# A change to a kernel

A Trainium2 kernel in Tile for eight cores. Each change is traced through the code before it is run; then its result is given, and at the end why.

## The inputs

From the reference program:

~~~python
D_MODEL = 2048
BATCH = 1
SEQ = 256
DEPTH = 2
CHUNK = 64
EPS = 1e-6
A_BLOCK = 128
A_GROUPS = 4
A_WIDTH = D_MODEL // 2
A_GROUP_DIM = A_WIDTH // A_GROUPS
B_WINDOWS = (2, 4, 8, 16)
B_GROUPS = len(B_WINDOWS)
B_WIDTH = D_MODEL // 2
B_GROUP_DIM = B_WIDTH // B_GROUPS
EVEN_IN = 2 * A_WIDTH + B_WIDTH
EVEN_MIX = A_WIDTH + B_WIDTH
C_HEADS = 16
C_HEAD_DIM = 128
C_WIDTH = C_HEADS * C_HEAD_DIM
Q_BLOCK = 128
ODD_IN = 3 * C_WIDTH + C_HEADS
D_FF = 5632
CONV_WIDTH = 3
N_EVEN = (DEPTH + 1) // 2
N_ODD = DEPTH // 2
kernel_name = 'hybrid_gmlp_pool_fox_encoder'
_drawn_inputs = setup_float32
def setup_float32(seed: int = 0) -> dict:
    key = jax.random.key(0)
    ks = jax.random.split(key, 20)
    f32 = jnp.float32
    def nrm(k, shape, scale):
        return jax.random.normal(k, shape, f32) * scale
    return {
        'x': nrm(ks[0], (BATCH, SEQ, D_MODEL), 1.0),
        'norm_mix_g': 1.0 + nrm(ks[1], (DEPTH, D_MODEL), 0.05),
        'norm_ffn_g': 1.0 + nrm(ks[2], (DEPTH, D_MODEL), 0.05),
        'final_norm_g': 1.0 + nrm(ks[3], (D_MODEL,), 0.05),
        'w_in_even': nrm(ks[4], (N_EVEN, D_MODEL, EVEN_IN), D_MODEL ** -0.5),
        'ln_v_g': 1.0 + nrm(ks[5], (N_EVEN, A_GROUPS, A_GROUP_DIM), 0.05),
        'ln_v_b': nrm(ks[6], (N_EVEN, A_GROUPS, A_GROUP_DIM), 0.02),
        'w_spatial': nrm(ks[7], (N_EVEN, A_GROUPS, A_BLOCK, A_BLOCK), A_BLOCK ** -0.5),
        'b_spatial': 1.0 + nrm(ks[8], (N_EVEN, A_GROUPS, A_BLOCK), 0.1),
        'w_pool': nrm(ks[9], (N_EVEN, B_GROUPS, B_GROUP_DIM, B_GROUP_DIM), B_GROUP_DIM ** -0.5),
        'pool_scale': 1.0 + nrm(ks[10], (N_EVEN, B_WIDTH), 0.1),
        'w_out_even': nrm(ks[11], (N_EVEN, EVEN_MIX, D_MODEL), EVEN_MIX ** -0.5),
        'w_in_odd': nrm(ks[12], (N_ODD, D_MODEL, ODD_IN), D_MODEL ** -0.5),
        'b_forget': jax.random.uniform(ks[13], (N_ODD, C_HEADS), f32, 1.0, 5.0),
        'w_out_odd': nrm(ks[14], (N_ODD, C_WIDTH, D_MODEL), C_WIDTH ** -0.5),
        'w_up': nrm(ks[15], (DEPTH, D_MODEL, 2 * D_FF), D_MODEL ** -0.5),
        'conv_w': nrm(ks[16], (DEPTH, CONV_WIDTH, 2 * D_FF), CONV_WIDTH ** -0.5),
        'conv_b': nrm(ks[17], (DEPTH, 2 * D_FF), 0.02),
        'w_down': nrm(ks[18], (DEPTH, D_FF, D_MODEL), D_FF ** -0.5),
    }
def setup_float32(seed=0):
    import zlib
    import numpy as np
    out = dict(_drawn_inputs(seed))
    spreads = {}
    factors = {'ln_v_g': 3.074, 'ln_v_b': 7.312, 'conv_b': 3.409}
    for name, (base, spread) in spreads.items():
        noise = np.random.default_rng([zlib.crc32(name.encode()), seed]).standard_normal(out[name].shape)
        drawn = base * np.exp(spread * noise) if base else spread * noise
        out[name] = __import__('jax').numpy.asarray(drawn.astype(out[name].dtype))
    for name, factor in factors.items():
        out[name] = (out[name] * factor).astype(out[name].dtype)
    return out
def setup_inputs():
    return {k: jnp.asarray(v).astype(jnp.bfloat16) for k, v in setup_float32(0).items()}
~~~

## The kernel

This version passes the check below.

~~~python
import numpy as np
import ml_dtypes
from concourse import mybir
import concourse.bass as bass
bf = mybir.dt.bfloat16
f32 = mybir.dt.float32
AF = mybir.ActivationFunctionType
ALU = mybir.AluOpType
AX = mybir.AxisListType
ET = mybir.EngineType
GROUPS = [list(range(8))]
D, KB, T = 2048, 16, 128
FF, FC = 5632, 704
EPS = 1e-6
WINDOWS = (2, 4, 8, 16)
def input_shard_spec():
    ab = ("core_a", "core_b")
    al = ("core_a", "core_b", "hbm")
    return {
        "w_spatial": (None, ab, None, None),
        "b_spatial": (None, ab, None),
        "ln_v_g": (None, ab, None),
        "ln_v_b": (None, ab, None),
        "w_pool": (None, ab, None, None),
        "pool_scale": (None, ab),
        "w_out_odd": (None, al, None),
        "w_down": (None, al, None),
    }
def _tables():
    b16 = ml_dtypes.bfloat16
    k = np.arange(128)
    ident = np.eye(128)
    neg_u = -(k[:, None] <= k[None, :]).astype(np.float64)
    neg_1 = -np.ones((128, 128))
    mask = np.where(k[None, :] > k[:, None], -1e30, 0.0)
    m32 = np.arange(32)
    sel = [((k[:, None] % 16 == m32[None, :] % 16) & (m32[None, :] // 16 == c)) for c in range(2)]
    oh = np.zeros((128, 4, 128))
    for n in range(4):
        for c in range(2):
            for j in range(4):
                oh[n * 8 + c * 4 + j, n, (k // 32 == j) & ((k % 32) // 16 == c)] = 1
    const = np.concatenate([neg_u, neg_1, mask], axis=1).astype(b16)
    sel = np.concatenate(sel, axis=1).astype(b16)
    oh = oh.reshape(128, 512)[0:32].astype(b16)
    e = ((k[:, None] % 16 == k[None, :] % 16) / D).astype(np.float32)
    tab = np.zeros((8, 128, 5, 128), b16)
    for core in range(8):
        if core % 2 == 0:
            tab[core, :, 0] = ident
            continue
        w = WINDOWS[core // 2]
        s, t = k[:, None], k[None, :]
        cnt = np.minimum(k + 1, w)
        inside = ((s <= t) & (s > t - w)).astype(np.float64)
        b0 = inside / cnt - ident
        hi = b0.astype(b16)
        tab[core, :, 1] = hi
        tab[core, :, 2] = b0 - hi.astype(np.float64)
        tab[core, :, 3] = inside / w - ident
        tab[core, :, 4] = (s - 128 > t - w) / w
    return ident.astype(b16), const, sel, oh, e, tab
def kernel(tc, ins, outs):
    from contextlib import ExitStack
    with ExitStack() as st:
        _body(tc, tc.nc, ins, outs[0], st)
def _sync_dep(tc, frm, to, why):
    tc.add_manual_dep(frm.ins, to.ins.name, mybir.DependencyInfo(mybir.DependencyClass.Sync, mybir.DependencyReason.DATA), reason=why)
class _Side:
    def __init__(self, gen):
        self.gen, self.ready, self.done, self.result = gen, 0.0, False, None
    def step(self, weave):
        try:
            cost, wait = next(self.gen)
            weave.t += cost
            self.ready = weave.t + wait
        except StopIteration as e:
            self.done, self.result = True, e.value
class _Weave:
    def __init__(self):
        self.t, self.sides, self.later, self.seq = 0.0, [], [], 0
    def start(self, gen):
        s = _Side(gen)
        s.step(self)
        self.sides.append(s)
        return s
    def at(self, delay, fn):
        self.seq += 1
        self.later.append((self.t + delay, self.seq, fn))
        self.later.sort(key=lambda e: e[:2])
    def _run_later(self, limit):
        while self.later and self.later[0][0] <= limit:
            self.later.pop(0)[2]()
    def flush(self):
        self._run_later(float("inf"))
    def tick(self, cost):
        self.t += cost
        while True:
            due = [s for s in self.sides if not s.done and s.ready <= self.t]
            s = min(due, key=lambda s: s.ready) if due else None
            self._run_later(min(self.t, s.ready) if s else self.t)
            if s is None:
                break
            s.step(self)
        self.sides = [s for s in self.sides if not s.done]
    def finish(self, side):
        while not side.done:
            self.t = max(self.t, side.ready)
            self._run_later(self.t)
            side.step(self)
        return side.result
def _body(tc, nc, ins, out, st):
    pid = nc.sync.partition_id()
    gpid = nc.gpsimd.partition_id()
    ident_np, const_np, sel_np, oh_np, e_np, tab_np = _tables()
    sel_d = nc.inline_tensor(sel_np, name="tab_sel")
    oh_d = nc.inline_tensor(oh_np, name="tab_oh")
    ident_d = nc.inline_tensor(ident_np, name="tab_ident")
    const_d = nc.inline_tensor(const_np, name="tab_const")
    e_d = nc.inline_tensor(e_np, name="tab_e")
    tab_d = nc.inline_tensor(tab_np, name="tab_core")
    wp = st.enter_context(tc.sbuf_pool(name="weights", bufs=1))
    ap_ = st.enter_context(tc.sbuf_pool(name="acts", bufs=1))
    sc = st.enter_context(tc.sbuf_pool(name="scratch", bufs=2))
    ps_mm = st.enter_context(tc.psum_pool(name="ps_mm", bufs=4))
    ps_tr = st.enter_context(tc.psum_pool(name="ps_tr", bufs=3))
    ps_f = st.enter_context(tc.psum_pool(name="ps_f", bufs=1))
    wz = ap_.tile([128, 512], bf, name="wz")
    nc.vector.memset(wz[:], 0.0)
    def warm(n):
        f = ps_f.tile([128, 512], f32, name="fold")
        for _ in range(n):
            nc.tensor.matmul(f[:], wz[:, 0:128], wz[:], start=True, stop=True)
    def mm_tile():
        return ps_mm.tile([128, 512], f32, name="mm")
    def tr_tile():
        return ps_tr.tile([128, 4, 128], bf, name="tr")
    x = ins["x"]
    W = _Weave()
    big = []
    limit = [4000]
    def load(dst, src, kb, after=None):
        i = nc.sync.dma_start(out=dst, in_=src)
        acc = 0
        for j, k in reversed(big):
            acc += k
            if acc >= limit[0]:
                _sync_dep(tc, i, j, "load window")
                break
        if gate[0] is not None:
            _sync_dep(tc, i, gate[0], "load gate")
        big.append((i, kb))
        return i
    gate = [None]
    xin = [sc.tile([128, D], bf, name=f"xin{n}", tag="psum_out") for n in range(2)]
    idt = ap_.tile([128, 128], bf, name="idt")
    ident = idt[:]
    g0row = ap_.tile([16, 128], bf, name="g0row")
    nc.gpsimd.dma_start(out=idt[:], in_=ident_d[:, :])
    nc.scalar.dma_start(out=xin[0][:, 0:1024], in_=x[0, 0:128, 0:1024])
    nc.scalar.dma_start(out=xin[0][:, 1024:2048], in_=x[0, 0:128, 1024:2048])
    nc.scalar.dma_start(out=g0row[:], in_=ins["norm_mix_g"][0].rearrange("(k p) -> k p", p=128))
    nc.scalar.preload_act_table_set("gelu_and_others")
    wsr = ap_.tile([128, 128], bf, name="wsr")
    bsr = ap_.tile([128, 1], bf, name="bsr")
    craw = ap_.tile([8, 2, 704], bf, name="craw")
    for v in range(2):
        nc.gpsimd.dma_start(out=craw[0:6, v, :], in_=ins["conv_w"].rearrange("l j c -> j l c")[:, :, bass.ds(gpid * FC + v * FF, FC)])
        nc.gpsimd.dma_start(out=craw[6:8, v, :], in_=ins["conv_b"][:, bass.ds(gpid * FC + v * FF, FC)])
    grow = ap_.tile([32, 256], bf, name="grow")
    nc.gpsimd.dma_start(out=grow[0:16, :], in_=ins["norm_ffn_g"].rearrange("l (r f) -> (l r) f", f=256))
    nc.gpsimd.dma_start(out=grow[16:24, :], in_=ins["norm_mix_g"][1].rearrange("(r f) -> r f", f=256))
    nc.gpsimd.dma_start(out=grow[24:32, :], in_=ins["final_norm_g"].rearrange("(r f) -> r f", f=256))
    wie = ins["w_in_even"][0].rearrange("(k p) n -> p k n", p=128)
    lng = ap_.tile([128, 256], bf, name="lng")
    lnb = ap_.tile([128, 256], bf, name="lnb")
    win = {}
    for c, base in (("v", (pid // 2) * 256 + 1024), ("u", (pid // 2) * 256 + (pid % 2) * 2048)):
        win[c] = []
        for q in range(2):
            w = wp.tile([128, 8, 256], bf, name=f"win{c}{q}")
            load(w[:], wie[:, 8 * q:8 * q + 8, bass.ds(base, 256)], 512)
            win[c].append(w)
            if c == "u" and q == 0:
                load(lng[:], ins["ln_v_g"][0, 0].partition_broadcast(128), 64)
                load(lnb[:], ins["ln_v_b"][0, 0].partition_broadcast(128), 64)
                load(wsr[:], ins["w_spatial"][0, 0], 32)
                with nc.allow_non_contiguous_dma(reason="128 biases"):
                    load(bsr[:], ins["b_spatial"][0].rearrange("o p -> p o"), 16)
    tab = ap_.tile([128, 5, 128], bf, name="tab")
    tab_src = tab_d[bass.ds(pid, 1)].squeeze(0)
    load(tab[:, 0:3, :], tab_src[:, 0:3, :], 96)
    load(xin[1][:], x[0, 128:256, :], 512)
    wpl = ap_.tile([128, 2, 256], bf, name="wpl")
    load(wpl[:], ins["w_pool"][0, 0].rearrange("(c p) o -> p c o", p=128), 128)
    pscr = ap_.tile([128, 256], bf, name="pscr")
    load(pscr[:], ins["pool_scale"][0].partition_broadcast(128), 64)
    wo_e = [wp.tile([128, D], bf, name=f"woe{i}") for i in range(2)]
    for i in range(2):
        load(wo_e[i][:].rearrange("p (k f) -> p k f", k=2), ins["w_out_even"][0][bass.ds((pid // 2) * 256 + (pid % 2) * 1024, 256), i * 1024:i * 1024 + 1024].rearrange("(k p) f -> p k f", p=128), 512)
    load(tab[:, 3:5, :], tab_src[:, 3:5, :], 64)
    xob = sc.tile([128, D], bf, name="xob", tag="ag", bufs=1)
    for n in range(2):
        load(xob[32 * n:32 * n + 16, :], x[0, bass.ds(pid * 16 + n * 128, 16), :], 64)
    selt = ap_.tile([128, 64], bf, name="selt")
    load(selt[:], sel_d[:, :], 32)
    sel = [selt[:, 0:32], selt[:, 32:64]]
    em = ap_.tile([128, 128], f32, name="em")
    load(em[:], e_d[:, :], 64)
    oht = ap_.tile([32, 512], bf, name="oht")
    load(oht[:], oh_d[:, :], 16)
    onehot = oht[:].rearrange("p (n m) -> p n m", n=4)
    ct = ap_.tile([128, const_np.shape[1]], bf, name="ct")
    neg_u1 = ct[:, 0:256]
    neg_u = ct[:, 0:128]
    cmask = ct[:, 256:384]
    bfr = ap_.tile([128, 2], bf, name="bfr")
    gn = ap_.tile([128, 4, 256], bf, name="gn")
    G_FFN0, G_FFN1, G_MIX1, G_FINAL = range(4)
    limit[0] = 880
    def load_up(l, ch, t):
        src = ins["w_up"][l].rearrange("(k p) n -> p k n", p=128)
        o, wd, nk = ((0, 256, 8), (256, 448, 4))[ch]
        t[ch] = [[], []]
        for q in range(16 // nk):
            for v in range(2):
                w = wp.tile([128, nk, wd], bf, name=f"up{ch}{v}_{q}")
                load(w[:], src[:, q * nk:q * nk + nk, bass.ds(pid * FC + v * FF + o, wd)], 128 * nk * wd * 2 // 1024)
                t[ch][v].append(w)
                yield
    def up_w(t, v, m, k, width=128):
        ch, o = (0, m * 128) if m < 2 else (1, (m - 2) * 128)
        nk = 8 if ch == 0 else 4
        return t[ch][v][k // nk][:, k % nk, o:o + width]
    def down_tile(l, i):
        alias = ["winv0", "winv1", "winu0", "winu1", "woe0", "woe1"]
        w = wp.tile([128, D], bf, name=f"dn{l}_{i}", tag=f"dn{i}" if l == 0 else alias[i])
        if i == 5:
            nc.vector.memset(w[0:64, 0:1024], 0.0)
            nc.vector.memset(w[0:64, 1024:2048], 0.0)
        return w
    pads = {0: down_tile(0, 5)}
    def load_down(l, tiles):
        for i in range(6):
            w = pads[l] if i == 5 else down_tile(l, i)
            if i < 5:
                load(w[:], ins["w_down"][l, i * 128:i * 128 + 128, :], 512)
            else:
                load(w[64:128, :], ins["w_down"][l, 640:704, :], 256)
            tiles.append(w)
            yield
    def load_in_odd():
        src = ins["w_in_odd"][0].rearrange("(k p) n -> p k n", p=128)
        tiles = {}
        wf = wp.tile([128, KB, 2], bf, name="wiof")
        with nc.allow_non_contiguous_dma(reason="two forget columns"):
            load(wf[:], src[:, :, bass.ds(pid * 2 + 3 * 2048, 2)], 64)
        for s in (2, 0, 1):
            tiles[s] = []
            for q in range(2):
                w = wp.tile([128, 8, 256], bf, name=f"wio{s}_{q}")
                load(w[:], src[:, 8 * q:8 * q + 8, bass.ds(pid * 256 + s * 2048, 256)], 512)
                tiles[s].append(w)
        tiles['f'] = wf
        return tiles
    up, dn = {0: {}, 1: {}}, {0: [], 1: []}
    mhalf = ap_.tile([128, 1], f32, name="mhalf")
    nc.vector.memset(mhalf[:], -0.5)
    def rstd_of(dst, src, scale, eps=EPS):
        v = sc.tile([128, 1], f32, name="rs_v")
        nc.vector.tensor_scalar(v[:], src, scale, eps, ALU.mult, ALU.add)
        nc.gpsimd.tensor_tensor(dst, v[:], mhalf[:], ALU.pow)
    hts = {}
    def new_ht(n):
        h = sc.tile([128, KB, T + 2], bf, name="ht", bufs=3)
        if n == 0:
            nc.vector.memset(h[:, :, 0:2], 0.0)
        else:
            nc.vector.tensor_copy(h[:, :, 0:2], hts[0][:, :, T:T + 2])
        hts[n] = h
        return h
    xres = [ap_.tile([128, 256], f32, name=f"xres{n}") for n in range(2)]
    wst = ap_.tile([128, 128], bf, name="wst")
    bs = ap_.tile([128, 1], f32, name="bs")
    wps = ap_.tile([128, 2, 256], bf, name="wps")
    bfg = ap_.tile([128, 2], f32, name="bfg")
    cc = ap_.tile([128, 11, 8], f32, name="cc")
    gt0 = ap_.tile([128, KB], f32, name="gt0")
    def setup_even():
        t1 = tr_tile()
        nc.tensor.transpose(t1[:, 0, :], wsr[:], ident)
        nc.vector.tensor_copy(wst[:], t1[:, 0, :])
        nc.vector.memset(wst[64:128, 0:64], 0.0)
        nc.vector.tensor_copy(bs[:], bsr[:])
    def setup_wps():
        nc.vector.tensor_tensor(wps[:], wpl[:], pscr[:].unsqueeze(1).to_broadcast([128, 2, 256]), ALU.mult)
    def own_rows(m, n):
        for c in range(2):
            for j in range(4):
                o = c * 1024 + j * 256
                nc.tensor.matmul(m[32 * j:32 * j + 32, 0:256], sel[c][32 * n:32 * n + 16, :], xob[32 * n:32 * n + 16, o:o + 256], start=c == 0, stop=c == 1, tile_position=(32 * n, 32 * j), skip_group_check=True)
        nc.vector.tensor_copy(xres[n][:], m[:, 0:256])
    def gains(m, i):
        nc.tensor.matmul(m[:, 256:512], onehot[0:32, i, :], grow[:], start=True, stop=True)
        nc.vector.tensor_copy(gn[:, i, :], m[:, 256:512])
    def setup_late(part):
        if part < 2:
            m = mm_tile()
            own_rows(m, part)
            if part == 0:
                gains(m, G_FFN0)
        else:
            for i in (G_MIX1, G_FFN1, G_FINAL):
                gains(mm_tile(), i)
    def setup_conv():
        t2 = tr_tile()
        t2v = t2[:].rearrange("p a b -> p (a b)")
        for m in range(5):
            nc.tensor.transpose(t2v[:, 16 * m:16 * m + 8], craw[:, 0, m * 128:m * 128 + 128], ident[0:8, 0:8])
            nc.tensor.transpose(t2v[:, 16 * m + 8:16 * m + 16], craw[:, 1, m * 128:m * 128 + 128], ident[0:8, 0:8])
        nc.tensor.transpose(t2v[0:64, 80:88], craw[:, 0, 640:704], ident[0:8, 0:8])
        nc.tensor.transpose(t2v[64:128, 80:88], craw[:, 1, 640:704], ident[0:8, 0:8])
        nc.vector.tensor_copy(cc[:].rearrange("p a b -> p (a b)"), t2v[:, 0:88])
    delay = [0.0]
    def exchange(n, p_t, gi, last=False, slack=0.0, sent=None):
        r = sc.tile([128, D], bf, name="rcv", tag="rcv", bufs=1)
        with tc.collective(replica_groups=GROUPS, shared_outs=[r[:]], sems=1, stream=f"fold{n}") as col:
            (rs_,) = col.sems
            inc = col.remote_dma_broadcast_einops(r[:], p_t[:], remote_sem=rs_, rearrange="R (S p) f -> S (R p) f")
            col.wait_inc(rs_, inc, acquire=[r[:]])
        yield 0.0, 3.0 + delay[0] + slack
        f = ps_f.tile([128, 512], f32, name="fold")
        for c in range(2):
            for j in range(4):
                o = c * 1024 + j * 256
                nc.tensor.matmul(f[32 * j:32 * j + 32, 0:256], sel[c], r[:, o:o + 256], start=c == 0, stop=c == 1, tile_position=(0, 32 * j), skip_group_check=True)
        xr = xres[n]
        nc.vector.tensor_tensor(xr[:], f[:, 0:256], xr[:], ALU.add)
        junk = sc.tile([128, 256], bf, name="junk2", bufs=1)
        ssq = sc.tile([128, 1], f32, name="ssq2")
        nc.vector.scalar_tensor_tensor(junk[:], xr[:], 1.0, xr[:], ALU.mult, ALU.mult, accum_out=ssq[:])
        xg = sc.tile([128, 256], f32, name="xg", bufs=1)
        nc.vector.tensor_tensor(xg[:], xr[:], gn[:, gi, :], ALU.mult)
        yield 0.4, 0.9 + slack
        nc.tensor.matmul(f[:, 256:257], em[:], ssq[:], start=True, stop=True, skip_group_check=True)
        rs = sc.tile([128, 1], f32, name="rs2")
        rstd_of(rs[:], f[:, 256:257], 1.0)
        yield 0.2, 0.8 + slack
        h = sc.tile([32, 1024], bf, name="hsend", bufs=1)
        for j in range(4):
            dst, src, sca = h[:, 256 * j:256 * j + 256], xg[32 * j:32 * j + 32, :], rs[32 * j:32 * j + 32]
            if j % 2 == 0:
                done = nc.scalar.activation(dst, src, AF.Copy, scale=sca)
            else:
                nc.vector.tensor_scalar(dst, src, sca, None, ALU.mult)
        a = sc.tile([128, D], bf, name="ag", bufs=1)
        with tc.collective(replica_groups=GROUPS, shared_outs=[a[:]], sems=1, stream=f"norm{n}") as col:
            (rs_,) = col.sems
            inc = col.remote_dma_broadcast_einops(a[:], h[:], remote_sem=rs_, repeat="R (c p) f -> S (R p) (c f)", sizes={"c": 2})
            col.wait_inc(rs_, inc, acquire=[a[:]])
        if sent is not None:
            sent(done)
        if last:
            nc.sync.dma_start(out=out[0, n * 128:n * 128 + 128, :], in_=a[:])
            return None
        yield 0.0, 3.0 + delay[0] + slack
        ht = new_ht(n)
        for b in range(4):
            t = tr_tile()
            for i in range(4):
                kk = 4 * b + i
                nc.tensor.transpose(t[:, i, :], a[:, kk * 128:kk * 128 + 128], ident)
            dst = ht[:, 4 * b:4 * b + 4, 2:T + 2]
            if b % 2 == 0:
                nc.vector.tensor_copy(dst, t[:])
            else:
                nc.scalar.activation(dst, t[:], AF.Copy)
            yield 0.3, 0.3
        return ht
    evac = [None]
    def rows(tiles):
        return lambda k, o: tiles[k][:, o:o + 512]
    def out_proj(lhs, rhs, table=None, between=None):
        p_t = sc.tile([128, D], bf, name="psum_out", tag="psum_out")
        nk = len(lhs)
        body = max(nk - 2, 1) if nk > 2 else nk - 1
        if table is not None:
            W.at(1.9 if nk > 2 else 0.0, lambda: nc.scalar.preload_act_table_set(table))
        for pair in range(2):
            if pair == 1:
                W.flush()
                if between is not None:
                    between()
            ms = [mm_tile() for _ in range(2)]
            for ks in [range(body)] + [(k,) for k in range(body, nk)]:
                for i in range(2):
                    o = (2 * pair + i) * 512
                    for k in ks:
                        row = lhs[k].get() if isinstance(lhs[k], Block) else lhs[k]
                        nc.tensor.matmul(ms[i][:], row, rhs(k, o), start=k == 0, stop=k == nk - 1)
                        W.tick(0.265)
                    if ks[-1] == nk - 1:
                        if i == 0:
                            nc.vector.tensor_copy(p_t[:, o:o + 512], ms[i][:])
                        else:
                            evac[0] = nc.scalar.activation(p_t[:, o:o + 512], ms[i][:], AF.Copy)
        return p_t
    class Even:
        p_keep = {}
        def __init__(self, n):
            self.n = n
        def norm(self):
            junk = sc.tile([128, D], bf, name="junk", tag="rcv", bufs=1)
            ssq = sc.tile([128, 1], f32, name="ssq")
            nc.scalar.activation(junk[:], xin[self.n][:], AF.Square, accum_out=ssq[:])
            self.ssq = ssq
        def rstd(self):
            self.rs = sc.tile([128, 1], f32, name="rsx")
            rstd_of(self.rs[:], self.ssq[:], 1.0 / D)
        def xt(self, parts=(0, 1, 2, 3)):
            n = self.n
            if parts[0] == 0:
                self.ht = sc.tile([128, KB, T + 2], bf, name="ht", bufs=3)
            for b in parts:
                t = tr_tile()
                for i in range(4):
                    kk = 4 * b + i
                    nc.tensor.transpose(t[:, i, :], xin[n][:, kk * 128:kk * 128 + 128], ident)
                nc.vector.tensor_tensor(self.ht[:, 4 * b:4 * b + 4, 2:T + 2], t[:], gt0[:, 4 * b:4 * b + 4].unsqueeze(2).to_broadcast([128, 4, 128]), ALU.mult)
                W.tick(0.3)
        def mm(self, c, quarters=(0, 1, 2, 3)):
            if quarters[0] == 0:
                self.m = mm_tile()
            for q in quarters:
                for k in range(4 * q, 4 * q + 4):
                    nc.tensor.matmul(self.m[:, 0:256], self.ht[:, k, 2:T + 2], win[c][k // 8][:, k % 8, :], start=k == 0, stop=k == KB - 1)
                W.tick(0.53)
        def v(self):
            zv = sc.tile([128, 256], f32, name="zv", bufs=1)
            nc.scalar.activation(zv[:], self.m[:, 0:256], AF.Gelu, scale=self.rs[:])
            bst = sc.tile([128, 6], f32, name="bst")
            nc.vector.bn_stats(bst[:], zv[:])
            mv = sc.tile([128, 2], f32, name="mv")
            nc.vector.bn_aggr(mv[:], bst[:])
            vn = sc.tile([128, 256], f32, name="vn", bufs=1)
            rs = sc.tile([128, 1], f32, name="rsv")
            rstd_of(rs[:], mv[:, 1:2], 1.0)
            nc.vector.scalar_tensor_tensor(vn[:], zv[:], mv[:, 0:1], lng[:], ALU.subtract, ALU.mult)
            self.vl = sc.tile([128, 256], bf, name="vl")
            nc.vector.scalar_tensor_tensor(self.vl[:], vn[:], rs[:], lnb[:], ALU.mult, ALU.add)
        def u(self):
            pt = sc.tile([128, 256], bf, name="ptok")
            self.p_keep[self.n] = pt
            nc.scalar.activation(pt[:], self.m[:, 0:256], AF.Copy, scale=self.rs[:])
            self.ut = sc.tile([128, 256], bf, name="ut")
            nc.scalar.activation(self.ut[:], self.m[:, 0:256], AF.Gelu, scale=self.rs[:])
        def gate(self):
            g = mm_tile()
            nc.tensor.matmul(g[:, 0:256], wst[:], self.vl[:], start=True, stop=True)
            self.ya = sc.tile([128, 256], bf, name="ya")
            nc.vector.scalar_tensor_tensor(self.ya[:], g[:, 0:256], bs[:], self.ut[:], ALU.add, ALU.mult)
            W.tick(0.15)
        def pool(self):
            n = self.n
            d = mm_tile()
            bands = [(0, 1), (0, 2)] if n == 0 else [(1, 3), (0, 4)]
            for i in range(2):
                for a, (src, b) in enumerate(bands):
                    nc.tensor.matmul(d[:, i * 128:i * 128 + 128], self.p_keep[src][:, i * 128:i * 128 + 128], tab[:, b, :], start=a == 0, stop=a == 1)
            self.d = sc.tile([128, 2, 128], bf, name="dpool")
            nc.scalar.activation(self.d[:].rearrange("p a b -> p (a b)"), d[:, 0:256], AF.Copy)
            W.tick(0.27)
        def combine(self):
            y = mm_tile()
            for i in range(2):
                cs = slice(i * 128, i * 128 + 128)
                for a in range(2):
                    nc.tensor.matmul(y[:, cs], wps[:, a, cs], self.d[:, a, :], start=a == 0, stop=False)
                nc.tensor.matmul(y[:, cs], self.ya[:, cs], tab[:, 0, :], start=False, stop=True)
            self.yt = sc.tile([128, 2, 128], bf, name="yt")
            nc.vector.tensor_copy(self.yt[:].rearrange("p a b -> p (a b)"), y[:, 0:256])
            W.tick(0.4)
        def project(self, between=None):
            def half(k, o):
                c = k * 1024 + o % 1024
                return wo_e[o // 1024][:, c:c + 512]
            return out_proj([self.yt[:, 0, :], self.yt[:, 1, :]], half, between=between)
    act5 = [[ap_.tile([128, 128], bf, name=f"act5_{l}_{n}") for n in range(2)] for l in range(2)]
    for l in range(2):
        for n in range(2):
            nc.vector.memset(act5[l][n][0:64, :], 0.0)
    class Block:
        def __init__(self, ap):
            self.ap, self.done = ap, False
        def get(self):
            if not self.done:
                W.flush()
            assert self.done
            return self.ap
    def conv(dst, psum, l, m, then):
        tap = lambda j: cc[:, m, 2 * j + l:2 * j + l + 1]
        mid = {}
        def first():
            mid["c1"] = sc.tile([128, 128], f32, name="cv1", bufs=3)
            nc.scalar.activation(mid["c1"][:], psum[:, 2:130], AF.Identity, scale=tap(2), bias=tap(3))
        def second():
            mid["c2"] = sc.tile([128, 128], f32, name="cv2", bufs=3)
            nc.vector.scalar_tensor_tensor(mid["c2"][:], psum[:, 1:129], tap(1), mid["c1"][:], ALU.mult, ALU.add)
        def third():
            nc.vector.scalar_tensor_tensor(dst, psum[:, 0:128], tap(0), mid["c2"][:], ALU.mult, ALU.add)
        for delay, fn in ((0.1, first), (0.55, second), (0.95, third), *((1.35 + 0.3 * i, f) for i, f in enumerate(then))):
            W.at(delay, fn)
    def ffn_up(l, n, ht, blocks):
        lhs = []
        for m in blocks:
            if m < 5:
                cg = sc.tile([128, 128], f32, name="cg", bufs=3)
                cvv = sc.tile([128, 128], bf, name="cvv", bufs=3)
                sg = sc.tile([128, 128], bf, name="sg", bufs=3)
                ac = sc.tile([128, 128], bf, name=f"act{m}")
                blk = Block(ac[:])
                def silu(sg=sg, cg=cg):
                    nc.scalar.activation(sg[:], cg[:], AF.Silu)
                def mult(sg=sg, cvv=cvv, blk=blk):
                    nc.vector.tensor_tensor(blk.ap, sg[:], cvv[:], ALU.mult)
                    blk.done = True
                for half, (dst, then) in enumerate(((cg, silu), (cvv, mult))):
                    m_t = mm_tile()
                    for k in range(KB):
                        nc.tensor.matmul(m_t[:, 0:130], up_w(up[l], half, m, k), ht[:, k, :], start=k == 0, stop=k == KB - 1)
                        if k % 4 == 3:
                            W.tick(0.27)
                    conv(dst[:], m_t[:, 0:130], l, 2 * m + half, (then,))
            else:
                m_t = mm_tile()
                for k in range(KB):
                    for half in range(2):
                        nc.tensor.matmul(m_t[64 * half:64 * half + 64, 0:130], up_w(up[l], half, m, k, 64), ht[:, k, :], start=k == 0, stop=k == KB - 1, tile_position=(0, 64 * half), skip_group_check=True)
                    if k % 4 == 3:
                        W.tick(0.27)
                cg = sc.tile([128, 128], f32, name="cg", bufs=3)
                sg = sc.tile([128, 128], f32, name="sg5", bufs=1)
                blk = Block(act5[l][n][:])
                def silu5(sg=sg, cg=cg):
                    nc.scalar.activation(sg[64:128, :], cg[0:64, :], AF.Silu)
                def mult5(sg=sg, cg=cg, blk=blk):
                    nc.vector.tensor_tensor(blk.ap[64:128, :], sg[64:128, :], cg[64:128, :], ALU.mult)
                    blk.done = True
                conv(cg[:], m_t[:, 0:130], l, 10, (silu5, mult5))
            lhs.append(blk)
        return lhs
    kv = {}
    def odd(n, ht):
        mv = mm_tile()
        for k in range(KB):
            nc.tensor.matmul(mv[:, 0:2], ht[:, k, 2:T + 2], wio['f'][:, k, :], start=k == 0, stop=k == KB - 1)
        W.tick(0.6)
        z = sc.tile([128, 2], f32, name="fz")
        nc.vector.tensor_tensor(z[:], mv[:, 0:2], bfg[:], ALU.add)
        e = sc.tile([128, 2], f32, name="fe")
        nc.vector.tensor_scalar(e[:], z[:], -1.0, None, ALU.mult)
        nc.vector.tensor_tensor(e[:], z[:], e[:], ALU.min)
        nc.scalar.activation(e[:], e[:], AF.Exp)
        l1 = sc.tile([128, 2], f32, name="fl")
        nc.scalar.activation(l1[:], e[:], AF.Ln, bias=1.0)
        lf = sc.tile([128, 2], f32, name="flf")
        nc.vector.scalar_tensor_tensor(lf[:], z[:], 0.0, l1[:], ALU.min, ALU.subtract)
        hi = sc.tile([128, 2, 128], bf, name="lhi")
        nc.vector.tensor_copy(hi[:], lf[:].unsqueeze(2).to_broadcast([128, 2, 128]))
        lo = sc.tile([128, 2, 128], bf, name="llo")
        nc.vector.tensor_tensor(lo[:], lf[:].unsqueeze(2).to_broadcast([128, 2, 128]), hi[:], ALU.subtract)
        m2 = mm_tile()
        for k in range(KB):
            nc.tensor.matmul(m2[:, 0:256], ht[:, k, 2:T + 2], wio[2][k // 8][:, k % 8, :], start=k == 0, stop=k == KB - 1)
            if k % 4 == 3:
                W.tick(0.53)
        vt = sc.tile([128, 2, 128], bf, name="vt")
        nc.scalar.activation(vt[:].rearrange("p a b -> p (a b)"), m2[:, 0:256], AF.Copy)
        qt = sc.tile([128, 2, 128], bf, name="qt")
        kt = sc.tile([128, 2, 128], bf, name="kt")
        kv[n] = (kt, vt, hi, lo)
        kl = 128 * (n + 1)
        ss = []
        def qk(a, b):
            m1 = mm_tile()
            for k in range(KB):
                nc.tensor.matmul(m1[:, 0:128], wio[b][k // 8][:, k % 8, a * 128:a * 128 + 128], ht[:, k, 2:T + 2], start=k == 0, stop=k == KB - 1)
                if k % 4 == 3:
                    W.tick(0.27)
            if b == 0:
                nc.scalar.activation(qt[:, a, :], m1[:, 0:128], AF.Copy, scale=128.0 ** -0.5)
            else:
                nc.vector.tensor_copy(kt[:, a, :], m1[:, 0:128])
        qk(0, 0)
        qk(0, 1)
        qk(1, 0)
        ss.append(logits(n, 0, qt, hi, lo))
        soft = [softmax(ss[0], kl)]
        next(soft[0])
        qk(1, 1)
        ss.append(logits(n, 1, qt, hi, lo))
        soft.append(softmax(ss[1], kl))
        pbs = [next(g) for g in soft[:1]]
        next(soft[1])
        pbs.append(next(soft[1]))
        W.tick(1.5)
        att = []
        pts = []
        for h in range(2):
            t = tr_tile()
            for b in range(n + 1):
                nc.tensor.transpose(t[:, b, :], pbs[h][:, b * 128:b * 128 + 128], ident)
            ptt = sc.tile([128, 2, 128], bf, name="ptt")
            if h == 0:
                nc.vector.tensor_copy(ptt[:, 0:n + 1, :], t[:, 0:n + 1, :])
            else:
                nc.scalar.activation(ptt[:, 0:n + 1, :], t[:, 0:n + 1, :], AF.Copy)
            pts.append(ptt)
        for h in range(2):
            o = mm_tile()
            for b in range(n + 1):
                nc.tensor.matmul(o[:, 0:128], kv[b][1][:, h, :], pts[h][:, b, :], start=b == 0, stop=b == n)
            at = sc.tile([128, 128], bf, name=f"att{h}")
            if h == 0:
                nc.vector.tensor_copy(at[:], o[:, 0:128])
            else:
                nc.scalar.activation(at[:], o[:, 0:128], AF.Copy)
            att.append(at[:])
            W.tick(0.5)
        return out_proj(att, rows(wo_o), "silu_and_others" if n == 1 else None)
    def logits(n, a, qt, hi, lo):
        s = mm_tile()
        for b in range(n + 1):
            nc.tensor.matmul(s[:, b * 128:b * 128 + 128], qt[:, a, :], kv[b][0][:, a, :], start=b == 0, stop=False, skip_group_check=True)
        if n == 1:
            for x_ in kv[0][2:]:
                nc.tensor.matmul(s[:, 0:256], x_[:, a, :], neg_u1, start=False, stop=False, skip_group_check=True)
        dg = s[:, n * 128:n * 128 + 128]
        for x_ in (hi, lo):
            nc.tensor.matmul(dg, x_[:, a, :], neg_u, start=False, stop=False, skip_group_check=True)
        nc.tensor.matmul(dg, ident, cmask, start=False, stop=True, skip_group_check=True)
        W.tick(0.4)
        return s
    def softmax(s, kl):
        mx = sc.tile([128, 1], f32, name="mx")
        nc.vector.reduce_max(mx[:], s[:, 0:kl], axis=AX.X)
        nc.vector.tensor_scalar(mx[:], mx[:], -1.0, None, ALU.mult)
        pe = sc.tile([128, 256], f32, name="pe", bufs=2)
        sm = sc.tile([128, 1], f32, name="smx")
        nc.scalar.activation(pe[:, 0:kl], s[:, 0:kl], AF.Exp, bias=mx[:], accum_out=sm[:])
        yield
        nc.vector.reciprocal(sm[:], sm[:])
        pb = sc.tile([128, 256], bf, name="pb")
        nc.vector.tensor_scalar(pb[:, 0:kl], pe[:, 0:kl], sm[:], None, ALU.mult)
        yield pb
    def program():
        warm(7)
        t0 = tr_tile()
        nc.tensor.transpose(t0[:, 0, 0:KB], g0row[:], ident[0:16, 0:16])
        nc.vector.tensor_copy(gt0[:], t0[:, 0, 0:KB])
        e0, e1 = Even(0), Even(1)
        def some(gen, k):
            for _ in range(k):
                next(gen, None)
        upA0, upB0 = load_up(0, 0, up[0]), load_up(0, 1, up[0])
        def rest():
            some(upB0, 9)
            some(load_down(0, dn[0]), 9)
            load(ct[:], const_d[:, :], 100)
            load(bfr[:], ins["b_forget"][0, bass.ds(pid * 2, 2)].partition_broadcast(128), 8)
            wio.update(load_in_odd())
            for i in range(2):
                wo_o.append(wp.tile([128, D], bf, name=f"woo{i}"))
                load(wo_o[i][:], ins["w_out_odd"][0, i * 128:i * 128 + 128, :], 512)
        e0.norm()
        e0.xt((0, 1, 2))
        e0.mm("v", (0,))
        e0.xt((3,))
        e0.rstd()
        e0.mm("v", (1, 2, 3))
        e0.v()
        warm(4)
        e0.mm("u", (0, 1))
        setup_even()
        warm(4)
        e0.mm("u", (2, 3))
        e0.u()
        warm(2)
        e0.gate()
        e0.pool()
        setup_wps()
        e1.xt((0,))
        e0.combine()
        e1.norm()
        e1.xt((1, 2, 3))
        e1.rstd()
        e1.mm("v")
        e1.v()
        def between():
            e1.mm("u")
            e1.u()
        x0 = W.start(exchange(0, e0.project(between), G_FFN0))
        some(upA0, 4)
        setup_late(0)
        e1.gate()
        nc.scalar.preload_act_table_set("silu_and_others")
        e1.pool()
        setup_late(1)
        e1.combine()
        W.tick(0.3)
        x1 = W.start(exchange(1, e1.project(), G_FFN0))
        rest()
        setup_conv()
        setup_late(2)
        delay[0] = 1.0
        A = (0, 1)
        h0 = W.finish(x0)
        pads[1] = down_tile(1, 5)
        a0 = ffn_up(0, 0, h0, A)
        h1 = W.finish(x1)
        a1 = ffn_up(0, 1, h1, A)
        upA1, upB1, dn1 = load_up(1, 0, up[1]), load_up(1, 1, up[1]), load_down(1, dn[1])
        def gated(instr, *counts):
            gate[0] = instr
            for gen, k in zip((upA1, upB1, dn1), counts):
                some(gen, k)
            gate[0] = None
        a0 += ffn_up(0, 0, h0, (2, 3, 4, 5))
        a1 += ffn_up(0, 1, h1, (2,))
        x0 = W.start(exchange(0, out_proj(a0, rows(dn[0])), G_MIX1, slack=0.2, sent=lambda i: gated(i, 2, 0, 0)))
        gated(evac[0], 2, 0, 0)
        a1 += ffn_up(0, 1, h1, (3, 4, 5))
        x1 = W.start(exchange(1, out_proj(a1, rows(dn[0]), "natural_log_exp_and_others"), G_MIX1, sent=lambda i: gated(i, 0, 2, 0)))
        gated(evac[0], 0, 3, 0)
        nc.vector.tensor_copy(bfg[:], bfr[:])
        h0 = W.finish(x0)
        y0 = W.start(exchange(0, odd(0, h0), G_FFN1, sent=lambda i: gated(i, 0, 0, 2)))
        gated(evac[0], 0, 3, 1)
        h1 = W.finish(x1)
        y1 = W.start(exchange(1, odd(1, h1), G_FFN1, slack=0.7))
        gated(evac[0], 0, 0, 9)
        h0 = W.finish(y0)
        a0 = ffn_up(1, 0, h0, (0, 1, 2, 3, 4, 5))
        x0 = W.start(exchange(0, out_proj(a0, rows(dn[1])), G_FINAL, True, slack=0.7))
        h1 = W.finish(y1)
        a1 = ffn_up(1, 1, h1, (0, 1, 2, 3, 4, 5))
        x1 = W.start(exchange(1, out_proj(a1, rows(dn[1])), G_FINAL, True))
        W.finish(x0)
        W.finish(x1)
    wio, wo_o = {}, []
    with tc.manual_schedule(engines={ET.PE, ET.Activation, ET.DVE}):
        program()
~~~

## The check

Each version is built for the chip and then run in the instruction-level simulator with its race detector on. The run must end, and the outputs must be finite and agree with the reference within bounds. A version can fail by a data race, a semaphore race, a deadlock, NaN or inf, wrong values, a read of memory that it has not written, or a refusal by the build. The simulator fills memory that was never written with NaN and refuses most reads of bytes that still belong to an earlier tile. Tile gives a tile its slot at its first write; tiles of one tag take their slots in the order in which the code first writes them, while other ready work may be reordered; a deadlock over slots is found when the kernel is built. The race detector takes semaphore waits and drains, with what follows from them, as order. Queue order serves between TensorE's matmuls and transposes, except in the row-tile case below; on another engine it does not order a compute instruction's write after an earlier compute instruction's read, whatever the distance. It also counts as data races, when nothing orders them, two engines on one PSUM bank and 32-partition quadrant, reads included; two matmuls from different row tiles of one tiling mode into one bank and quadrant; and two Pool instructions in which different Q7 cores both read or both write the same 16 partitions, the cores being counted from each operand's start partition. A wait on an engine's compute instruction covers its earlier compute instructions. Most reads of SBUF or PSUM bytes last written under another tensor's name are refused, padding included.

## Change 1, to the kernel above

~~~diff
--- before.py
+++ after.py
@@ -105,9 +105,10 @@
         self.sides = [s for s in self.sides if not s.done]
     def finish(self, side):
         while not side.done:
-            self.t = max(self.t, side.ready)
+            s = min((s for s in self.sides if not s.done), key=lambda s: s.ready)
+            self.t = max(self.t, s.ready)
             self._run_later(self.t)
-            side.step(self)
+            s.step(self)
         return side.result
 def _body(tc, nc, ins, out, st):
     pid = nc.sync.partition_id()
@@ -181,6 +182,8 @@
             w = wp.tile([128, 8, 256], bf, name=f"win{c}{q}")
             load(w[:], wie[:, 8 * q:8 * q + 8, bass.ds(base, 256)], 512)
             win[c].append(w)
+            if c == "v" and q == 1:
+                load(xin[1][:], x[0, 128:256, :], 512)
             if c == "u" and q == 0:
                 load(lng[:], ins["ln_v_g"][0, 0].partition_broadcast(128), 64)
                 load(lnb[:], ins["ln_v_b"][0, 0].partition_broadcast(128), 64)
@@ -190,7 +193,6 @@
     tab = ap_.tile([128, 5, 128], bf, name="tab")
     tab_src = tab_d[bass.ds(pid, 1)].squeeze(0)
     load(tab[:, 0:3, :], tab_src[:, 0:3, :], 96)
-    load(xin[1][:], x[0, 128:256, :], 512)
     wpl = ap_.tile([128, 2, 256], bf, name="wpl")
     load(wpl[:], ins["w_pool"][0, 0].rearrange("(c p) o -> p c o", p=128), 128)
     pscr = ap_.tile([128, 256], bf, name="pscr")
@@ -222,8 +224,11 @@
         src = ins["w_up"][l].rearrange("(k p) n -> p k n", p=128)
         o, wd, nk = ((0, 256, 8), (256, 448, 4))[ch]
         t[ch] = [[], []]
-        for q in range(16 // nk):
-            for v in range(2):
+        order = [(q, v) for q in range(16 // nk) for v in range(2)]
+        if ch == 1:
+            order.sort(key=lambda e: e[1])
+        for q, v in order:
+            if True:
                 w = wp.tile([128, nk, wd], bf, name=f"up{ch}{v}_{q}")
                 load(w[:], src[:, q * nk:q * nk + nk, bass.ds(pid * FC + v * FF + o, wd)], 128 * nk * wd * 2 // 1024)
                 t[ch][v].append(w)
@@ -510,21 +515,22 @@
             nc.vector.scalar_tensor_tensor(dst, psum[:, 0:128], tap(0), mid["c2"][:], ALU.mult, ALU.add)
         for delay, fn in ((0.1, first), (0.55, second), (0.95, third), *((1.35 + 0.3 * i, f) for i, f in enumerate(then))):
             W.at(delay, fn)
-    def ffn_up(l, n, ht, blocks):
-        lhs = []
-        for m in blocks:
+    def ffn_up(l, n, ht, items):
+        for item in items:
+            m, halves = item if isinstance(item, tuple) else (item, None)
             if m < 5:
-                cg = sc.tile([128, 128], f32, name="cg", bufs=3)
-                cvv = sc.tile([128, 128], bf, name="cvv", bufs=3)
-                sg = sc.tile([128, 128], bf, name="sg", bufs=3)
-                ac = sc.tile([128, 128], bf, name=f"act{m}")
-                blk = Block(ac[:])
-                def silu(sg=sg, cg=cg):
-                    nc.scalar.activation(sg[:], cg[:], AF.Silu)
-                def mult(sg=sg, cvv=cvv, blk=blk):
-                    nc.vector.tensor_tensor(blk.ap, sg[:], cvv[:], ALU.mult)
-                    blk.done = True
-                for half, (dst, then) in enumerate(((cg, silu), (cvv, mult))):
+                for half in (0, 1) if halves is None else (halves,):
+                    if half == 0:
+                        dst = sc.tile([128, 128], f32, name="cg", bufs=3)
+                        sg = sgs[n, m] = sc.tile([128, 128], bf, name="sg", bufs=8)
+                        def then(sg=sg, cg=dst):
+                            nc.scalar.activation(sg[:], cg[:], AF.Silu)
+                    else:
+                        dst = sc.tile([128, 128], bf, name="cvv", bufs=3)
+                        blk = blocks[n, m] = Block(sc.tile([128, 128], bf, name=f"act{m}")[:])
+                        def then(sg=sgs[n, m], cvv=dst, blk=blk):
+                            nc.vector.tensor_tensor(blk.ap, sg[:], cvv[:], ALU.mult)
+                            blk.done = True
                     m_t = mm_tile()
                     for k in range(KB):
                         nc.tensor.matmul(m_t[:, 0:130], up_w(up[l], half, m, k), ht[:, k, :], start=k == 0, stop=k == KB - 1)
@@ -540,15 +546,16 @@
                         W.tick(0.27)
                 cg = sc.tile([128, 128], f32, name="cg", bufs=3)
                 sg = sc.tile([128, 128], f32, name="sg5", bufs=1)
-                blk = Block(act5[l][n][:])
+                blk = blocks[n, 5] = Block(act5[l][n][:])
                 def silu5(sg=sg, cg=cg):
                     nc.scalar.activation(sg[64:128, :], cg[0:64, :], AF.Silu)
                 def mult5(sg=sg, cg=cg, blk=blk):
                     nc.vector.tensor_tensor(blk.ap[64:128, :], sg[64:128, :], cg[64:128, :], ALU.mult)
                     blk.done = True
                 conv(cg[:], m_t[:, 0:130], l, 10, (silu5, mult5))
-            lhs.append(blk)
-        return lhs
+    sgs, blocks = {}, {}
+    def ffn_down(l, n, table=None):
+        return out_proj([blocks[n, m] for m in range(6)], rows(dn[l]), table)
     kv = {}
     def odd(n, ht):
         mv = mm_tile()
@@ -678,59 +685,59 @@
         e0.xt((3,))
         e0.rstd()
         e0.mm("v", (1, 2, 3))
+        warm(3)
+        e1.xt((0, 1, 2))
         e0.v()
-        warm(4)
-        e0.mm("u", (0, 1))
+        e1.norm()
+        e1.mm("v", (0,))
+        e1.xt((3,))
+        e1.rstd()
+        e1.mm("v", (1, 2, 3))
         setup_even()
-        warm(4)
-        e0.mm("u", (2, 3))
+        e1.v()
+        warm(2)
+        e0.mm("u")
         e0.u()
-        warm(2)
+        e1.mm("u")
         e0.gate()
         e0.pool()
         setup_wps()
-        e1.xt((0,))
         e0.combine()
-        e1.norm()
-        e1.xt((1, 2, 3))
-        e1.rstd()
-        e1.mm("v")
-        e1.v()
+        e1.u()
         def between():
-            e1.mm("u")
-            e1.u()
+            e1.gate()
+            e1.pool()
+            e1.combine()
+            nc.scalar.preload_act_table_set("silu_and_others")
         x0 = W.start(exchange(0, e0.project(between), G_FFN0))
         some(upA0, 4)
         setup_late(0)
-        e1.gate()
-        nc.scalar.preload_act_table_set("silu_and_others")
-        e1.pool()
-        setup_late(1)
-        e1.combine()
-        W.tick(0.3)
         x1 = W.start(exchange(1, e1.project(), G_FFN0))
         rest()
+        setup_late(1)
         setup_conv()
-        setup_late(2)
         delay[0] = 1.0
         A = (0, 1)
+        gates, vals = [(m, 0) for m in (2, 3, 4)], [(m, 1) for m in (2, 3, 4)]
         h0 = W.finish(x0)
         pads[1] = down_tile(1, 5)
-        a0 = ffn_up(0, 0, h0, A)
+        ffn_up(0, 0, h0, A)
         h1 = W.finish(x1)
-        a1 = ffn_up(0, 1, h1, A)
+        ffn_up(0, 1, h1, A)
+        setup_late(2)
         upA1, upB1, dn1 = load_up(1, 0, up[1]), load_up(1, 1, up[1]), load_down(1, dn[1])
         def gated(instr, *counts):
             gate[0] = instr
             for gen, k in zip((upA1, upB1, dn1), counts):
                 some(gen, k)
             gate[0] = None
-        a0 += ffn_up(0, 0, h0, (2, 3, 4, 5))
-        a1 += ffn_up(0, 1, h1, (2,))
-        x0 = W.start(exchange(0, out_proj(a0, rows(dn[0])), G_MIX1, slack=0.2, sent=lambda i: gated(i, 2, 0, 0)))
+        ffn_up(0, 0, h0, gates)
+        ffn_up(0, 1, h1, gates)
+        ffn_up(0, 0, h0, vals + [5])
+        x0 = W.start(exchange(0, ffn_down(0, 0), G_MIX1, slack=0.2, sent=lambda i: gated(i, 2, 0, 0)))
         gated(evac[0], 2, 0, 0)
-        a1 += ffn_up(0, 1, h1, (3, 4, 5))
-        x1 = W.start(exchange(1, out_proj(a1, rows(dn[0]), "natural_log_exp_and_others"), G_MIX1, sent=lambda i: gated(i, 0, 2, 0)))
+        ffn_up(0, 1, h1, vals + [5])
+        x1 = W.start(exchange(1, ffn_down(0, 1, "natural_log_exp_and_others"), G_MIX1, sent=lambda i: gated(i, 0, 2, 0)))
         gated(evac[0], 0, 3, 0)
         nc.vector.tensor_copy(bfg[:], bfr[:])
         h0 = W.finish(x0)
@@ -740,11 +747,11 @@
         y1 = W.start(exchange(1, odd(1, h1), G_FFN1, slack=0.7))
         gated(evac[0], 0, 0, 9)
         h0 = W.finish(y0)
-        a0 = ffn_up(1, 0, h0, (0, 1, 2, 3, 4, 5))
-        x0 = W.start(exchange(0, out_proj(a0, rows(dn[1])), G_FINAL, True, slack=0.7))
+        ffn_up(1, 0, h0, range(6))
+        x0 = W.start(exchange(0, ffn_down(1, 0), G_FINAL, True, slack=0.7))
         h1 = W.finish(y1)
-        a1 = ffn_up(1, 1, h1, (0, 1, 2, 3, 4, 5))
-        x1 = W.start(exchange(1, out_proj(a1, rows(dn[1])), G_FINAL, True))
+        ffn_up(1, 1, h1, range(6))
+        x1 = W.start(exchange(1, ffn_down(1, 1), G_FINAL, True))
         W.finish(x0)
         W.finish(x1)
     wio, wo_o = {}, []
~~~

### Trace

1. The diff in order.
   - `_Weave.finish`: steps the unfinished side with the smallest `ready` instead of only the named side. It touches the order of everything in `exchange`, tags "fold", "rcv", "xg", "hsend", "ag", "tr", "ht" among them.
   - Loads: `xin[1]` is loaded after `winv1`.
   - `load_up`: chunk 1 is loaded all v=0 first, then all v=1.
   - `ffn_up`: items may be (m, half). "sg" has 8 buffers; results go in `sgs` and `blocks`. `ffn_down` is new.
   - Program, even layer: e1's transposes, norm and v move ahead of e0's u. `between` now holds e1's gate, pool, combine and the table preload. `setup_late(1)` moves after the start of x1, and `setup_late(2)` after the second `ffn_up`.
   - FFN calls: layer 0 runs gates for both halves of the tokens, then values; layer 1 uses `range(6)`.

2. `finish`: can `min` see an empty list? `start` appends every side, and only `tick` drops sides, and only done ones. While `side` is not done it is in the list, so the `min` has an argument. That part closes.

3. `finish(x0)` by hand, with t0 the time at which x0 starts. `start` calls `s.step`, which reaches `yield 0.0, 3.0 + delay[0] + slack` with delay 0.0 and slack 0.0, so x0.ready = t0+3.00. Between the two starts, `setup_late(0)` and `some(upA0, 4)` hold no tick. `e1.project()` calls `out_proj` with nk = 2, body = 1: 2 pairs × 2 k-steps × 2 banks × `W.tick(0.265)` = 2.12. As 2.12 < 3.00, x0 takes no step there. x1 starts at t0+2.12, again with delay 0.0 because `delay[0] = 1.0` comes later, so x1.ready = t0+5.12. `rest`, `setup_late(1)` and `setup_conv` have no tick.

4. The loop in `finish(x0)`, trip by trip.
   - Trip 1: x0 (3.00) before x1 (5.12). x0 emits the fold, the add into `xr`, `junk2` and the write of `xg`. `yield 0.4, 0.9 + slack`: t = 3.40, x0.ready = 4.30.
   - Trip 2: x0 (4.30) before x1 (5.12). x0 emits the `em` matmul and `rstd_of`. `yield 0.2, 0.8 + slack`: t = 4.50, x0.ready = 5.30.
   - Trip 3: x1 (5.12) before x0 (5.30). t = 5.12, and x1 emits its fold section before x0 has emitted its `hsend` section.

   The old code would have stepped x0 here regardless.

5. What does x1 take in trip 3 that x0 still holds? "fold" has one buffer, but x0's last reader of `f`, the tensor_scalar in `rstd_of`, is already emitted in trip 2, so that slot frees. "rcv" likewise: x0's readers of `r` are the trip 1 matmuls. `junk2` has no later reader. `ssq2` has the pool's 2 buffers.

6. `xg = sc.tile([128, 256], f32, name="xg", bufs=1)` has one buffer. x1 writes it in trip 3 with `nc.vector.tensor_tensor(xg[:], xr[:], gn[:, gi, :], ALU.mult)`. x0's readers of its own `xg` are `src = xg[32 * j:32 * j + 32, :]`: `nc.scalar.activation` for j = 0, 2 and `nc.vector.tensor_scalar` for j = 1, 3. All four are emitted only in x0's fourth step, after x1's trip 3. The slot passes to x1 only when x0's four readers are finished. Two of them are on the Vector engine, behind x1's write.

7. May the Vector queue be reordered so that x0's readers go first? `tc.manual_schedule(engines={ET.PE, ET.Activation, ET.DVE})` wraps `program()` and names that engine, so its order is the code's order. The Trainium skill states that the Vector engine's queue is strict FIFO. x1's write waits for a slot that only instructions behind it release: a cycle over one slot. It does not depend on chance, as the times are Python numbers fixed at build time, with a margin of 0.18 against rounding.

8. Trip 4 onwards, for completeness: the next least ready is x0 at 5.30; t after trip 3 is 5.52, and x0 emits its readers then. That is too late for the queue order.

9. Remaining places: xob and "ag". `xob` has tag "ag", bufs=1, and `own_rows` for n = 1 now runs after x1 starts. x0's `a` comes only in its fourth step, inside `finish`, after `setup_late(1)`. `xres[1]` is also written there before x1's add. `gn` for G_FFN0 is written in `setup_late(0)`, ahead of x0's fold; the other gains are first read by the G_MIX1 exchanges, which come after `setup_late(2)`.

10. Even layer. e1.xt reads `xin[1]`, loaded under its own name. "psum_out" passes to `p_t` after both `xin` tiles' readers. The banks of "mm" (4): v of e0, v of e1, u of e0, u of e1, then gate, pool, combine of e0 take the first three again; each evacuation is emitted before its bank is needed, `e1.u()` before `e0.project` included. "zv", "vn" with one buffer are used by e0.v in full before e1.v. Nothing cyclic.

11. FFN. In chunk 1 the order of the sort is stable, so q rises within each v and `t[ch][v][k // nk]` still indexes rightly; 8 tiles are yielded, and counts 2+3+3 for `upB1` exhaust them. "sg": the gates for m = 2, 3, 4 of both token halves make 6 live tiles, and 8 are allowed; `vals` reads `sgs[n, m]` under the same key. `Block.get` flushes before an unready read. `act{m}` has 2 buffers for n = 0, 1. These hold up.

12. Weighing: the cycle over "xg" in steps 4 to 7 is certain on every schedule that keeps the coded order of the Vector engine, and it appears while the build allocates slots, before any value is computed. No other fault was found. Forecast: the build finds a deadlock, with x1's write of `xg` waiting for x0's `hsend` scaling behind it.

Verdict before the run: it deadlocks (chance of passing: 5 in 100).

### Result

The version deadlocked.

~~~text
concourse.bass_interp.DeadlockException: Deadlock detected!
Tile ag_625 (needed by I-627, InstRemoteDMABroadcastHostgenTriggerAnt from kernel.py::362) is waiting for a slot of tag 'ag' (without tag= or offset=, a tile's tag is its name) of pool 'scratch' (bufs=1); all of that tag's slots are held by ag_609.
Tile rcv_1389 (needed by I-1390, InstRemoteDMABroadcastHostgenTriggerAnt from kernel.py::332) is waiting for a slot of tag 'rcv' (without tag= or offset=, a tile's tag is its name) of pool 'scratch' (bufs=1); all of that tag's slots are held by rcv_1195.
Tile xg_602 (needed by I-603, InstTensorTensor from kernel.py::348) is waiting for a slot of tag 'xg' (without tag= or offset=, a tile's tag is its name) of pool 'scratch' (bufs=1); all of that tag's slots are held by xg_582.
If the tiles on a line above must be live at the same time, raise bufs= for their tag or give some of them another tag.
Core 0, ins I-606, InstTensorScalarPtr from kernel.py::360 deadlocked waiting for instruction I-603, InstTensorTensor from kernel.py::348 to start in instruction I-606
Core 0, ins I-608, InstTensorScalarPtr from kernel.py::360 deadlocked waiting for instruction I-606, InstTensorScalarPtr from kernel.py::360 to start in instruction I-608
Core 0, ins I-613, InstRemoteDMABroadcastHostgenTriggerAnt from kernel.py::364 deadlocked waiting for instruction I-606, InstTensorScalarPtr from kernel.py::360 to complete in instruction I-613
Core 0, ins I-613, InstRemoteDMABroadcastHostgenTriggerAnt from kernel.py::364 deadlocked waiting for instruction I-608, InstTensorScalarPtr from kernel.py::360 to complete in instruction I-613
Core 0, ins I-614, InstRemoteWaitInc from kernel.py::365 deadlocked waiting for instruction I-613, InstRemoteDMABroadcastHostgenTriggerAnt from kernel.py::364 to complete in instruction I-614
Core 0, ins I-618, InstTensorScalarPtr from kernel.py::276 deadlocked waiting for instruction I-608, InstTensorScalarPtr from kernel.py::360 to start in instruction I-618
[cut]
~~~

## Trying a fix

Steps 4 to 7 found it. I-603 (line 348), the second exchange's write of xg_602, waits for the slot of xg_582, whose Vector readers I-606 and I-608 (line 360) queue behind it. The ag and rcv waits follow. The repair supplies a second "xg" slot.

~~~diff
--- before.py
+++ after.py
@@ -345,5 +345,5 @@
         ssq = sc.tile([128, 1], f32, name="ssq2")
         nc.vector.scalar_tensor_tensor(junk[:], xr[:], 1.0, xr[:], ALU.mult, ALU.mult, accum_out=ssq[:])
-        xg = sc.tile([128, 256], f32, name="xg", bufs=1)
+        xg = sc.tile([128, 256], f32, name="xg", bufs=2)
         nc.vector.tensor_tensor(xg[:], xr[:], gn[:, gi, :], ALU.mult)
         yield 0.4, 0.9 + slack
~~~

Two exchanges at most are open, so two slots end the cycle and `finish` keeps its new order. The extra 1024 bytes per partition bring SBUF to about 204 KiB of roughly 208. By the weave's times x0's transposes start at 9.52, 10.12, 10.72 and 11.32, before x1's first at 11.42, so "ag" and the copy from `hts[0]` keep their order. "fold" passes on after 4.30, before 5.12. A hidden race remains the main risk. Chance of passing: 88 in 100.

The patched version passed the check.

The pass bears out the cause: with one line changed, the order that `finish` sets builds and passes, though nothing was run on a chip. The patch cures the fault, takes back none of the change and costs 1024 bytes per partition. The simulator's pass does not measure the forecast's space total. The "ag" order rests on the weave's 11.32 before 11.42; other costs or delays would need that tag looked at again.

## Why change 1 failed

The rule: a slot passes on only after the last reader of its tile, and `manual_schedule` keeps the Vector instructions in written order, so a write that needs that held slot and is placed before such a reader on that engine can never start. The second half comes from the code, and the message's wait "to start" confirms it. Before the change `side.step(self)` drove only x0 inside `finish(x0)`, so one "xg" slot was enough there.

On a chip. The build stops while the instructions are being ordered, so no program exists and nothing reaches a chip.

The trace in hindsight. Steps 3, 4, 6 and 7 decided it, and they hold. Recounted: 8 ticks × 0.265 = 2.12; x1 is ready at 5.12 against x0 at 5.30, a margin of 0.18; two of the four readers of `xg` are on the Vector engine. The counts in step 11 hold too: 2+3+3 = 8 tiles, and 6 live gate tiles against 8 "sg" buffers. The trace named no second fault, and the patched version passed with every other line of the change in place, so the order in steps 9 to 11 hid none that the check finds.

To carry over. When a change lets two generators interleave under a fixed engine order, compute their ready times and check each tag whose tiles live across a yield against its number of slots: if a write that needs a held slot comes, on one engine, before any reader of the tile that holds it, that slot can never free.
